# A change to a kernel

A Trainium2 kernel in raw Bass. Each change is traced through the code before it is run; then its result is given, and at the end why.

## The inputs

From the reference program:

~~~python
D_MODEL = 1024
BATCH = 1
SEQ = 256
DEPTH = 1
DEC_BATCH = 8
DEC_SEQ = 1
PAST_LEN = 2048
PAGE_SIZE = 128
N_META = 16
D_RNN = D_MODEL
N_GATE_BLOCKS = 16
GATE_BW = D_RNN // N_GATE_BLOCKS
CONV_W = 4
LRU_C = 8.0
N_HEADS = 16
HEAD_DIM = 64
N_KV = 2
GROUP = N_HEADS // N_KV
D_ATTN = N_HEADS * HEAD_DIM
D_KV = N_KV * HEAD_DIM
WINDOW = 128
BLOCK = 128
OFF_Q = D_RNN
OFF_K = OFF_Q + D_ATTN
OFF_V = OFF_K + D_KV
OFF_GR = OFF_V + D_KV
OFF_GA = OFF_GR + D_RNN
D_IN = OFF_GA + D_ATTN
D_MIX = D_RNN + D_ATTN
N_EXPERTS = 32
TOP_K = 4
D_FF = D_MODEL
SWIGLU_LIMIT = 7.0
SWIGLU_ALPHA = 1.702
MOE_BLOCK = 128
EPS = 1e-6
kernel_name = "hawk_swa_sink_moe_step"
_drawn_inputs = setup_inputs
def setup_inputs(seed: int = 0) -> dict:
    key = jax.random.key(seed)
    ks = jax.random.split(key, 28)
    f32 = jnp.float32
    def nrm(k, shape, scale):
        return jax.random.normal(k, shape, f32) * scale
    w_buf = min(WINDOW, PAST_LEN)
    a0 = jax.random.uniform(ks[15], (DEPTH, D_RNN), f32, 0.9, 0.999)
    return {
        "x_prompt": nrm(ks[0], (BATCH, SEQ, D_MODEL), 1.0),
        "x_sample": nrm(ks[1], (DEC_BATCH, DEC_SEQ, D_MODEL), 1.0),
        "cache_k": nrm(ks[2], (DEPTH, DEC_BATCH, w_buf, N_KV, HEAD_DIM), 1.0),
        "cache_v": nrm(ks[3], (DEPTH, DEC_BATCH, w_buf, N_KV, HEAD_DIM), 1.0),
        "state_conv": nrm(ks[4], (DEPTH, DEC_BATCH, CONV_W - 1, D_RNN), 1.0),
        "state_h": nrm(ks[5], (DEPTH, DEC_BATCH, D_RNN), 0.5),
        "meta_tokens": nrm(ks[6], (N_META, D_MODEL), 1.0),
        "norm_mix": 1.0 + nrm(ks[7], (DEPTH, D_MODEL), 0.02),
        "w_in": nrm(ks[8], (DEPTH, D_MODEL, D_IN), D_MODEL ** -0.5),
        "conv_w": nrm(ks[9], (DEPTH, CONV_W, D_RNN), CONV_W ** -0.5),
        "conv_b": nrm(ks[10], (DEPTH, D_RNN), 0.01),
        "w_rg": nrm(ks[11], (DEPTH, N_GATE_BLOCKS, GATE_BW, GATE_BW), GATE_BW ** -0.5),
        "b_rg": nrm(ks[12], (DEPTH, D_RNN), 0.01),
        "w_ig": nrm(ks[13], (DEPTH, N_GATE_BLOCKS, GATE_BW, GATE_BW), GATE_BW ** -0.5),
        "b_ig": nrm(ks[14], (DEPTH, D_RNN), 0.01),
        "lru_lambda": jnp.log(a0) - jnp.log1p(-a0),
        "attn_sinks": nrm(ks[16], (DEPTH, N_HEADS), 0.5),
        "w_out": nrm(ks[17], (DEPTH, D_MIX, D_MODEL), D_MIX ** -0.5),
        "norm_ffn": 1.0 + nrm(ks[18], (DEPTH, D_MODEL), 0.02),
        "w_router": nrm(ks[19], (DEPTH, D_MODEL, N_EXPERTS), D_MODEL ** -0.5),
        "b_router": nrm(ks[20], (DEPTH, N_EXPERTS), 0.01),
        "w_up": nrm(ks[21], (DEPTH, N_EXPERTS, D_MODEL, 2 * D_FF), D_MODEL ** -0.5),
        "b_up": nrm(ks[22], (DEPTH, N_EXPERTS, 2 * D_FF), 0.01),
        "w_down": nrm(ks[23], (DEPTH, N_EXPERTS, D_FF, D_MODEL), D_FF ** -0.5),
        "b_down": nrm(ks[24], (DEPTH, N_EXPERTS, D_MODEL), 0.01),
        "norm_final": 1.0 + nrm(ks[25], (D_MODEL,), 0.02),
    }
def setup_inputs(seed=0):
    import zlib
    import numpy as np
    out = dict(_drawn_inputs(seed))
    spreads = {}
    factors = {'b_rg': 25.01, 'b_ig': 12.166, 'b_up': 8.0, 'b_down': 8.0, 'norm_final': 7.877}
    for name, (base, spread) in spreads.items():
        noise = np.random.default_rng([zlib.crc32(name.encode()), seed]).standard_normal(out[name].shape)
        drawn = base * np.exp(spread * noise) if base else spread * noise
        out[name] = __import__('jax').numpy.asarray(drawn.astype(out[name].dtype))
    for name, factor in factors.items():
        out[name] = (out[name] * factor).astype(out[name].dtype)
    return out
~~~

## The kernel

This version passes the check below. Parts that the changes do not touch are left out, as marked.

~~~python
from collections import namedtuple
from contextlib import ExitStack
import numpy as np
import concourse.bass as bass
from concourse import mybir
F32 = mybir.dt.float32
BF16 = mybir.dt.bfloat16
I32 = mybir.dt.int32
U32 = mybir.dt.uint32
ALU = mybir.AluOpType
ACT = mybir.ActivationFunctionType
AX = mybir.AxisListType
P = 128
D = 1024
KB = D // P
# ... lines 16 to 24 left out
PAD = CONV_W - 1
N_HEADS, HEAD, N_KV = 16, 64, 2
GROUP = N_HEADS // N_KV
WINDOW = 128
OFF_Q, OFF_K = D, 2 * D
OFF_GR = OFF_K + 2 * N_KV * HEAD
OFF_GA = OFF_GR + D
# ... lines 32 to 37 left out
PAIRS = E_N // 2
ROUNDS = -(-NT // CAP)
NB = 512
RING = 8
SLOT = 4096
UP_LOADS = KB
PAIR_LOADS = UP_LOADS + KB // 2
# ... lines 45 to 49 left out
N_WIN, N_WOUT = len(W_IN_ORDER), D * 2 // P // 2
# ... lines 51 to 80 left out
    c[:, C_TRI:C_TRIO] = row < np.arange(P)
    c[:, C_TRIO:C_SEL] = row < np.arange(TRIO) % 32
    c[:, C_SEL:C_SL2] = row % E_N == np.arange(E_N)
    for kv in range(N_KV):
        head = GROUP * kv + 2 * (row[:, 0] % 64 // 16) + row[:, 0] // 64
        c[:, C_SL2 + kv] = np.array(SLOPES)[head]
        c[:, C_OH2 + N_HEADS * kv:C_OH2 + N_HEADS * (kv + 1)] = head[:, None] == np.arange(N_HEADS)
    head = row[:, 0] % N_HEADS
    c[:, C_SLD] = np.array(SLOPES)[head]
    c[:, C_OHD:C_END] = head[:, None] == np.arange(N_HEADS)
    return c
WIDE = 10
EXTRA = (2, 3)
WIDE_SLOT = {0: 4, 1: 5, 4: 6, 5: 7, 6: 0, 7: 1, 8: 2, 9: 3}
ORDER = (6, 7, 0, 1, 2, 3, 4, 5)
def trunk_slot(n):
    return (n + HALF - 1) % HALF
def ring_place(n):
    slot = ORDER[n % RING]
# ... lines 100 to 106 stand in the diff
mult_ready drive_ready rnn_gated bias_step score_done biased rowmax negmax sink_exp exp_done denom rden p_scaled
pt_done pt_evac_a pt_evac_v pv_done pv_evac qd_ready dsc_done dsc_ready dst_done
q2_ready d_p_tr d_p_ready q2_p_tr q2_p_ready d_pv_done d_pv_ready q2_pv_done q2_pv_ready sinkcol_step
x_biased x_negmax x_sink_exp x_exp x_scaled attn_gated wout_used final_added x2_ready
split_copy split_sub h2_tr logits_done negtop top_exp selb_ready rank_done flag_ready cast_ready gather_oh weight_oh
gather_done xt_ready up_done glu_ready lin_ready sig_ready gated_ready y_ready ytr_done yt_ready gwt_tr
gwt_ready yd_ready combine_done added ring_used window_stored
y_final stored router_step lru_step x_step
""".split()
def program(nc, c_in, vec_cols, x_cols, conv_states, h_states, gate_w, key_cols, cache_k, cache_v, state_conv, w_in,
            attn_sinks, w_out, w_router, b_router, w_up, b_up,
            w_down, b_down, norm_final,
            y_prompt, y_sample, new_k_p, new_v_p, new_k_s, new_v_s, new_conv_s, conv_cols, h_cols):
    ctx = ExitStack()
    with ctx:
        def sb(name, shape, dt=F32):
            return ctx.enter_context(nc.sbuf_tensor(name, shape, dt))
        s = namedtuple("Semaphores", SEMS)(*[ctx.enter_context(nc.semaphore(n)) for n in SEMS])
        ring_full = [ctx.enter_context(nc.semaphore(f"ring_full{i}")) for i in range(RING)]
        block_full = [ctx.enter_context(nc.semaphore(f"block_full{i}")) for i in range(HALF)]
        bank = [ctx.enter_context(nc.psum_tensor(f"bank{i}", [P, NB], F32)) for i in range(8)]
        ring = sb("ring", [P, RING, SLOT])
        blocks = ring[:, 0:RING // 2, :].rearrange("p a b -> p (a b)").rearrange("p (a b) -> p a b", a=HALF)
        x_tok = sb("x_tok", [P, 2, D])
        x_tail = sb("x_tail", [P, NB])
        h_tok = sb("h_tok", [P, 3, D])
        keep = sb("keep", [P, C_KEEP])
        ident, iota = keep[:, C_ID:C_ID + P], keep[:, C_IOTA:C_KEEP]
        bias_parts = sb("bias_parts", [3 * E_N, 3 * D], BF16)
# ... lines 136 to 142 left out
        NRM, CW, CB, BR, BI, LAM, NFF = 0, 8, 40, 48, 56, 64, 72
# ... lines 144 to 146 left out
        stat = sb("stat", [P, 16])
# ... lines 148 to 154 left out
        h_tail = sb("h_tail", [P, D], BF16)
# ... lines 156 to 196 left out
        assert o <= MOE + 2 * SLOT
# ... lines 198 to 200 left out
        y_e, o = at(0, [1, D])
        y_t, o = at(o, [KB, P])
        yd, o = at(o, [1, D])
        glu, o = at(o, [2, COLS])
        lin, o = at(o, [2, COLS])
        assert o == SLOT
# ... lines 207 to 225 left out
        extra1, o = at(MOE, [1, SLOT])
        extra0, o = at(o, [1, SLOT])
        extra = (extra0[:, 0, :], extra1[:, 0, :])
        extra_full = (s.extra_full0, s.extra_full1)
        norm_b, norm_t, junk = extra0[:, 0, 0:D], extra0[:, 0, D:D + NB], extra1[:, 0, :]
        parts = h_tok[:, :, :].rearrange("p a d -> p (a d)").bitcast(BF16).rearrange("p (t i d) -> p t i d", t=2, i=3)
# ... lines 232 to 246 left out
        bias_in = upper[0:3 * E_N, pair_at:pair_at + 3 * D]
        wg = h_tok[:, 0, :].rearrange("p (a j c) -> p a j c", a=2, j=KB)
        kc_t = h_tok[:, 2, :].rearrange("p (b c) -> p b c", b=B_S)
# ... lines 250 to 257 left out
        def combined_bank(unit, last):
            return bank[(0, 1, 2, 3, 6)[unit] if last else 6 + unit % 2]
        block = ctx.enter_context(nc.Block())
        @block.sync
        def _(eng):
            eng.dma_start(vec[:, :], vec_cols).then_inc(s.rows_loaded, 16)
            for half, sem in enumerate((s.xa_loaded, s.xb_loaded)):
                k = slice(KB // 2 * half, KB // 2 * (half + 1))
                eng.dma_start(x_raw[:, k, :], x_cols[:, k, :]).then_inc(sem, 16)
            for n in range(TRUNK):
# ... lines 268 to 274 left out
                elif n == 4:
                    eng.dma_start(kc_t[:, :, :], key_cols).then_inc(s.keys_loaded, 16)
                    eng.dma_start(vc[:, :, :], cache_v[0].rearrange("b r k d -> r b (k d)")).then_inc(s.cache_loaded, 16)
                elif n == HALF:
                    eng.dma_start(wr[:, :, :], w_router[0].rearrange("(k p) e -> p k e", p=P)).then_inc(s.router_loaded, 16)
                    eng.dma_start(br[:, :], b_router.to_broadcast([P, E_N])).then_inc(s.router_loaded, 16)
                elif n == 20:
                    eng.wait_ge(s.window_stored, 16 * 10)
                    eng.wait_ge(s.kd_ready, 2)
                    eng.dma_start(x_res[:, :, :], x_cols[:, :, N_META:T]).then_inc(s.x_loaded, 16)
                    eng.wait_ge(s.lru_step, 2 * KB + 3)
                    for part in range(3):
                        eng.dma_start(bias_in[E_N * part:E_N * (part + 1), 0:2 * D], b_up[0]).then_inc(s.bias_loaded, 16)
                        eng.dma_start(bias_in[E_N * part:E_N * (part + 1), 2 * D:], b_down[0]).then_inc(s.bias_loaded, 16)
                if n >= HALF:
                    eng.wait_ge(s.proj_done, 2 * (n - HALF) + 2)
                src = w_in[n] if n < N_WIN else w_out[n - N_WIN]
                eng.dma_start(blocks[:, trunk_slot(n), :], src).then_inc(block_full[trunk_slot(n)], 16)
                if n == 10:
                    eng.wait_ge(s.kvtok_ready, 6)
                    eng.wait_ge(s.cache_loaded, 16)
                    first = L - WINDOW - P
                    for tok, new, win in ((kt4, new_k_p, new_k_s), (vt, new_v_p, new_v_s)):
                        w = tok.rearrange("p t (k r) -> p t k r", k=N_KV)
                        out = new[0, 0]
                        for kv in range(N_KV):
                            eng.dma_start(out[0:P - first, kv, :], w[first:P, 1, kv, 0:HEAD]).then_inc(s.window_stored, 16)
# ... lines 302 to 313 stand in the diff
            eng.wait_ge(s.bias_step, 5)
            eng.wait_ge(s.rnn_gated, 4)
            eng.wait_ge(s.staged, 2)
            for n in range(2 * PAIR_LOADS):
                pos = n % WIDE
                if pos in EXTRA:
                    dst, full = extra[EXTRA.index(pos)], extra_full[EXTRA.index(pos)]
                else:
                    dst, full = ring[:, WIDE_SLOT[pos], :], ring_full[WIDE_SLOT[pos]]
                if n >= WIDE:
                    eng.wait_ge(s.ring_used, n - WIDE + 1)
                elif pos not in EXTRA and WIDE_SLOT[pos] < RING // 2:
                    eng.wait_ge(s.wout_used, 2 * WIDE_SLOT[pos] + 2)
                expert_dma(n // PAIR_LOADS, n, dst, full)
            for n in range(2 * PAIR_LOADS):
                slot = ring_place(n)[0]
                eng.wait_ge(s.ring_used, 2 * PAIR_LOADS + n - (WIDE if n < RING else RING) + 1)
                expert_dma(2 + n // PAIR_LOADS, n, ring[:, slot, :], ring_full[slot])
                if n == RING:
                    scale = norm_final.rearrange("(o d) -> o d", o=1)
                    eng.dma_start(norm_b, scale.to_broadcast([P, D])).then_inc(s.fnorm_loaded, 16)
                    for half in range(2):
                        eng.dma_start(norm_t[64 * half:64 * half + 64, :],
                                      scale[:, NB * half:NB * (half + 1)].to_broadcast([64, NB])).then_inc(s.fnorm_loaded, 16)
            with eng.Fori(2, PAIRS // 2) as it:
                for n in range(2 * PAIR_LOADS):
                    slot = ring_place(n)[0]
                    eng.wait_ge(s.ring_used, 2 * PAIR_LOADS * it + (n - RING + 1))
                    expert_dma(2 * it + n // PAIR_LOADS, n, ring[:, slot, :], ring_full[slot])
            eng.wait_ge(s.flag_ready, 1)
            more = eng.value_load(flag[0:1, 0:1], min_val=0, max_val=1)
            with eng.If(more > 0):
                with eng.Fori(1, ROUNDS) as rnd:
                    with eng.Fori(0, PAIRS // 2) as it:
                        for n in range(2 * PAIR_LOADS):
                            slot = ring_place(n)[0]
                            eng.wait_ge(s.ring_used, PAIR_LOADS * PAIRS * rnd + 2 * PAIR_LOADS * it + (n - RING + 1))
                            expert_dma(2 * it + n // PAIR_LOADS, n, ring[:, slot, :], ring_full[slot])
# ... lines 352 to 362 stand in the diff
        def _(eng):
            eng.memset(ones[:, :], 1.0).then_inc(s.zeroed, 1)
            eng.memset(ones_f, 1.0).then_inc(s.zeroed, 1)
            eng.memset(xr[:, :, 0:PAD], 0.0).then_inc(s.zeroed, 1)
            eng.memset(q_t[:, :, 0:N_META], 0.0).then_inc(s.zeroed, 1)
            eng.memset(m_t[:, 0:KB, 0:N_META], 0.0).then_inc(s.zeroed, 1)
            eng.memset(q2z[:, :, :], 0.0).then_inc(s.zeroed, 1)
            eng.memset(qdz[:, :, :], 0.0).then_inc(s.zeroed, 1)
            eng.memset(p_2[:, KEYS2:P + 32], 0.0).then_inc(s.zeroed, 1)
            eng.memset(xt[:, :, :], 0.0).then_inc(s.zeroed, 1)
            eng.memset(x_tail[:, :], 0.0).then_inc(s.zeroed, 1)
            for j in range(KB):
                eng.wait_ge(s.gate_evac, 3 * j + 3)
                eng.wait_ge(s.ix_ready, j)
                eng.tensor_tensor(b_t[:, j, :], b_t[:, j, :], xc[:, j, :], ALU.mult).then_inc(s.ix_ready, 1)
            eng.wait_ge(s.xr_ready, KB)
            eng.tensor_copy(conv_out[:, :, :], xr[:, :, L:PAD + T]).then_inc(s.staged, 1)
            eng.wait_ge(s.ix_ready, KB)
            eng.wait_ge(s.lru_step, 2 * KB + 3)
# ... lines 382 to 387 left out
            def split(m):
                cols = slice(P * m, P * (m + 1))
                for i in range(2):
# ... lines 391 to 395 left out
                    eng.tensor_tensor(rs[:, :, :], rs[:, :, :] if i else x_tok[:, :, cols], parts[:, :, i, cols],
# ... lines 397 to 402 left out
            eng.wait_ge(s.rstd_ready, 1)
            for i in range(3):
                eng.tensor_copy(rp[:, i, 0:3], rr[:, 0:3] if i else stat[:, 9:12]).then_inc(s.rp_step, 1)
                eng.wait_ge(s.rp_step, 3 * i + 1)
                r = slice(0, TRIO - (0, 8, 40)[i])
                eng.tensor_copy(rt[r, 0:1], rp[r, i, 2:3]).then_inc(s.rp_step, 1)
                eng.tensor_tensor(rr[:, 0:3], rr[:, 0:3] if i else stat[:, 9:12], rp[:, i, 0:3], ALU.subtract)\
                   .then_inc(s.rp_step, 1)
                eng.wait_ge(s.rp_step, 3 * i + 3)
            split(KB - 1)
        @block.scalar
        def _(eng):
            act = eng.activation
            eng.wait_ge(s.consts_set, 2)
            act(stat[:, 12:13], eps[:, :], ACT.Sqrt)
            eng.dma_start(keep[:, :], c_in[:, 0:C_KEEP]).then_inc(s.consts_loaded, 16)
            eng.wait_ge(s.rows_loaded, 16)
            for half, sem in enumerate((s.xa_loaded, s.xb_loaded)):
                eng.wait_ge(sem, 16)
                for k in range(KB // 2 * half, KB // 2 * (half + 1), 2):
                    act(xn[:, k, :], x_raw[:, k, :], ACT.Copy, scale=vec[:, NRM + k:NRM + k + 1]).then_inc(s.xn_a, 1)
            act(sq[:, 0:KB // 2, :], x_raw[:, 0:KB // 2, :], ACT.Square).then_inc(s.sq_done, 1)
            eng.wait_ge(s.sum_done, 1)
            act(rstd_b, bank[7][:, 0:T], ACT.Sqrt, bias=eps[:, :], scale=1.0 / D).then_inc(s.root, 1)
            eng.wait_ge(s.sp_in, 1)
            act(sm[:, 8:16], sm[:, 0:8], ACT.Exp).then_inc(s.sp_exp, 1)
            def evac(n, dst, **kw):
                eng.wait_ge(s.proj_done, n + 1)
                return act(dst, proj_bank(n)[:, 0:dst.shape[-1]], kw.pop("func", ACT.Copy), **kw)
            def gate_evacs(j):
                eng.wait_ge(s.gate_done, 2 * j + 1)
                act(a_t[:, j, :], bank[4][:, 0:T], ACT.Sigmoid, bias=vec[:, BR + j:BR + j + 1]).then_inc(s.gate_evac, 1)
                eng.wait_ge(s.gate_done, 2 * j + 2)
                for h in range(2):
                    here, there = slice(64 * h, 64 * h + 64), slice(64 - 64 * h, 128 - 64 * h)
                    act(b_t[there, j, :], bank[5][here, 0:T], ACT.Sigmoid, bias=vec[here, BI + j:BI + j + 1])\
                        .then_inc(s.gate_evac, 1)
            eng.wait_ge(s.zeroed, 3)
            for j in range(KB):
                evac(BLK_XR + j, xr[:, j, PAD:PAD + T]).then_inc(s.xr_ready, 1)
                act(xc[:, j, :], proj_bank(BLK_XR + j)[:, 0:T], ACT.Identity, bias=vec[:, CB + j:CB + j + 1],
                    scale=vec[:, CW + 8 * PAD + j:CW + 8 * PAD + j + 1]).then_inc(s.proj_evac, 1)
# ... lines 445 to 450 left out
            eng.dma_start(new_conv_s, state_conv[0, :, 1:PAD, :]).then_inc(s.stored, 16)
            for cache, new in ((cache_k, new_k_s), (cache_v, new_v_s)):
                eng.dma_start(new[0, :, 0:WINDOW - 1], cache[0, :, 1:WINDOW]).then_inc(s.stored, 16)
            def attention_exp(j):
                for p in range(2):
# ... lines 456 to 458 left out
                    act(sm[:, col + 4:col + 6], sm[:, col + 2:col + 4], ACT.Exp, bias=sinks[:, h:h + 1])\
                        .then_inc(s.sink_exp, 1)
                    buf = probs[:, 2 * (j % 2) + p, :]
                    for i, (lo, hi) in enumerate(((0, P), (P, 3 * P))):
                        act(buf[:, lo:hi], buf[:, lo:hi], ACT.Exp, bias=sm[:, col + 2 + i:col + 3 + i],
                            accum_out=sm[:, col + i:col + i + 1]).then_inc(s.exp_done, 1)
            def extra_exp(n, buf, width):
                col = 32 + 6 * n
                eng.wait_ge(s.x_negmax, n + 1)
                act(sm[:, col + 2:col + 3], sm[:, col + 1:col + 2], ACT.Exp, bias=snk[:, n:n + 1])\
                    .then_inc(s.x_sink_exp, 1)
                act(buf[:, 0:width], buf[:, 0:width], ACT.Exp, bias=sm[:, col + 1:col + 2],
                    accum_out=sm[:, col:col + 1]).then_inc(s.x_exp, 1)
            for n in range(BLK_Q, 2 * N_WIN):
                st, j = n - ATT, (n - BLK_Q) % KB
                if n < BLK_GR:
                    evac(n, q_t[:, j, N_META:T], scale=HEAD ** -0.5).then_inc(s.proj_evac, 1)
# ... lines 476 to 479 left out
                else:
                    if j == 0:
                        eng.wait_ge(s.staged, 1)
                        eng.wait_ge(s.conv_ready, KB)
                        eng.dma_start(conv_cols, conv_out[:, :, :]).then_inc(s.stored, 16)
# ... lines 485 to 487 left out
                elif n < BLK_Q + 3:
# ... lines 489 to 491 left out
                    for i in range(4 * (j - 1), 4 * (j - 1) + 4):
                        act(tanh_t[:, i, :], a_t[:, i, :], ACT.Tanh, scale=decay[:, i:i + 1]).then_inc(s.tanh_ready, 1)
                        eng.wait_ge(s.tanh_ready, i + 1)
                        act(a_t[:, i, :], a_t[:, i, :], ACT.Exp, scale=decay[:, KB + i:KB + i + 1]).then_inc(s.decay_ready, 1)
                if n == BLK_Q + 3:
                    eng.wait_ge(s.var_ready, KB)
                    act(tanh_t[:, :, :], tanh_t[:, :, :], ACT.Sqrt).then_inc(s.mult_ready, 1)
# ... lines 499 to 539 left out
            act(stat[:, 13:14], eps[:, :], ACT.Sqrt)
            eng.wait_ge(s.staged, 2)
            eng.dma_start(h_cols, h_out[:, :, :]).then_inc(s.stored, 16)
            def exponentials():
                for t in range(3):
                    n = P if t < 2 else TRIO
                    eng.wait_ge(s.negtop, 1)
                    act(ex[0:n, t, :], lg[0:n, t, 0:E_N], ACT.Exp, bias=ntop[0:n, t:t + 1]).then_inc(s.top_exp, 1)
            eng.wait_ge(s.zeroed, 10)
            eng.wait_ge(s.stored, 16 * 5)
            for m in range(KB):
                tb, cols, half = bank[2 + m % 2], slice(P * m, P * (m + 1)), m // (KB // 2)
                eng.wait_ge(s.h2_tr, m + 1)
                for t in range(3):
                    n = P if t < 2 else TRIO
                    act(parts[0:n, t % 2, 2 - t // 2, cols], tb[0:n, P * t:P * (t + 1)], ACT.Square, accum_out=ss[0:n, t, m:m + 1])\
                        .then_inc(s.squares, 1)
                both = tb[:, 0:2 * P].rearrange("p (t c) -> p t c", t=2)
                act(x_tok[:, :, cols], both, ACT.Copy)
                if m == KB - 1:
                    eng.wait_ge(s.sumsq, 1)
                    act(stat[:, 6:9], stat[:, 0:3], ACT.Sqrt, bias=eps[:, :], scale=1.0 / D).then_inc(s.root, 1)
# ... lines 562 to 576 left out
            def yd_copy(q, c):
                if c == 0:
                    eng.wait_ge(s.combine_done, 5 * q)
                eng.wait_ge(s.ring_used, PAIR_LOADS * q + (UP_LOADS + 2 * c + 2))
                act(yd[:, NB * c:NB * (c + 1)], bank[4 + c][:, :], ACT.Copy).then_inc(s.yd_ready, 1)
            def sigmoid(q, n):
# ... lines 583 to 587 left out
                act(sig[:, n % 2, :], glu[:, n % 2, :], ACT.Sigmoid, scale=ALPHA).then_inc(s.sig_ready, 1)
            def rrow_copy(q):
                eng.wait_ge(s.rrow_done, q + 1)
                act(rrow, bank[2][:, 0:P], ACT.Copy).then_inc(s.rrow_ready, 1)
            def xe_copy(q, half):
                eng.wait_ge(s.gather_done, 2 * q + (half + 1))
                for i in range(4):
                    j = 4 * half + i
                    ins = act(xe[:, j, :], bank[half][:, P * i:P * (i + 1)], ACT.Copy, scale=vec[:, NFF + j:NFF + j + 1])
# ... lines 597 to 624 left out
            with eng.Fori(1, PAIRS // 2 - 1) as it:
                for u in range(2):
                    pair(2 * it + u, True)
                    yd_copies(2 * it + u)
            pair(PAIRS - 2, True)
            yd_copies(PAIRS - 2)
            pair(PAIRS - 1, False)
            more = eng.value_load(flag[0:1, 0:1], min_val=0, max_val=1)
            with eng.If(more > 0):
                with eng.Fori(PAIRS // 2, PAIRS // 2 * ROUNDS) as it:
                    for u in range(2):
                        yd_copies(2 * it + u - 1)
                        rrow_copy(2 * it + u)
                        xe_copy(2 * it + u, 0)
                        xe_copy(2 * it + u, 1)
                        pair(2 * it + u, False)
                eng.wait_ge(s.combine_done, 5 * (PAIRS * ROUNDS - 1))
                eng.wait_ge(s.ring_used, PAIR_LOADS * PAIRS * ROUNDS)
            act(stat[:, 14:15], eps[:, :], ACT.Sqrt)
            def square(step, x, n, col):
                eng.wait_ge(s.final_added, step + 1)
                act(junk[0:n, NB * step:NB * (step + 1)], x, ACT.Square, accum_out=stat[0:n, col:col + 1])\
                    .then_inc(s.squares, 1)
            yd_copy(PAIRS - 1, 0)
            yd_copy(PAIRS - 1, 1)
# ... lines 650 to 669 stand in the diff
            def keep_warm(n, b):
                for _ in range(n):
                    mm(b[:, :], ones[:, :], ones[:, 0:1].to_broadcast([P, NB]), start=True, stop=True)
            eng.wait_ge(s.zeroed, 1)
            keep_warm(22, bank[7])
            def norm_sum():
                eng.wait_ge(s.sq_add, 3)
                eng.wait_ge(s.zeroed, 2)
                mm(bank[7][:, 0:T], ones_f, ssum, start=True, stop=True).then_inc(s.sum_done, 1)
                eng.wait_ge(s.consts_loaded, 16)
            def scores(j):
                eng.wait_ge(s.proj_evac, BLK_Q + j - 1)
                eng.wait_ge(s.zeroed, 4)
                eng.wait_ge(s.kd_ready, 2)
                eng.wait_ge(s.biased, 2 * j)
                kv = j // 4
                for lo, n in ((0, P), (P, 2 * P)):
                    for p in range(2):
                        h = slice(64 * p, 64 * p + 64)
# ... lines 689 to 709 left out
            def after_kv():
                eng.wait_ge(s.kv_evac, 2)
                for i in range(2):
                    for t, (lo, n) in enumerate(TILES):
                        tr = eng.transpose(bank[6 + i][0:n, P * t:P * (t + 1)], kv_t[:, i, lo:lo + n], ident)
                    tr.then_inc(s.kv_tr, 1)
            def keys_major():
                eng.wait_ge(s.kvtok_ready, 6)
                for kv in range(N_KV):
                    for t, (lo, n) in enumerate(TILES):
# ... lines 720 to 753 left out
            def last_p():
# ... lines 755 to 757 left out
                eng.wait_ge(s.zeroed, 8)
                tr = eng.transpose(bank[4][0:64, 3 * P:4 * P], p_2[:, P:P + 64], ident)
                tr.then_inc(s.q2_p_tr, 1)
            def sample_pv():
                eng.wait_ge(s.d_p_ready, 1)
                eng.wait_ge(s.q2_p_ready, 3)
                eng.wait_ge(s.newkv_loaded, 16)
# ... lines 765 to 822 left out
            eng.wait_ge(s.zeroed, 10)
# ... lines 824 to 861 left out
            def biases(n0, n1, b0):
                for n in range(n0, n1):
                    mm(bank[b0 + n - n0][:, :], chosen[:, :], bias_parts[:, NB * n:NB * (n + 1)],
# ... lines 865 to 889 left out
            def slot_rows(q, b):
                eng.wait_ge(s.gather_oh, q + 1)
                eng.wait_ge(s.rp_step, 9)
# ... lines 893 to 897 left out
                m.then_inc(s.rrow_done, 1)
# ... lines 899 to 908 left out
                return m
            def gather_half(q, half):
                if half == 0:
                    slot_rows(q, 2)
                gather(q, range(4 * half, 4 * half + 4), half).then_inc(s.gather_done, 1)
            def combine(q, unit, last=False):
                if unit == 0:
                    eng.wait_ge(s.gwt_ready, q + 1)
                    eng.wait_ge(s.yd_ready, 2 * q + (1 if last else 2))
                elif unit == 4 and last:
                    eng.wait_ge(s.yd_ready, 2 * q + 2)
                elif unit >= 2 and not last:
                    eng.wait_ge(s.added, 5 * q + (unit - 1))
                b = combined_bank(unit, last)
                if unit < 4:
                    lo, c = P * (unit // 2), unit % 2
                    m = mm(b[:, :], gw_t[:, lo:lo + P], yd[:, NB * c:NB * (c + 1)], start=True, stop=True)
                else:
                    for c in range(2):
# ... lines 928 to 933 stand in the diff
                    tr = eng.transpose(bank[6 + half][:, P * i:P * (i + 1)],
                                       y_e[:, P * (4 * half + i):P * (4 * half + i + 1)], ident)
                tr.then_inc(s.ytr_done, 1)
            def full(u, i, it):
                n = PAIR_LOADS * u + i
                if isinstance(it, int) and it == 0:
                    pos, turn = n % WIDE, n // WIDE
                    if pos in EXTRA:
                        eng.wait_ge(extra_full[EXTRA.index(pos)], 16 * (turn + 1))
                        return extra[EXTRA.index(pos)]
                    eng.wait_ge(ring_full[WIDE_SLOT[pos]], 16 * (turn + 1))
                    return ring[:, WIDE_SLOT[pos], :]
                slot, turn = ring_place(n)
                eng.wait_ge(ring_full[slot], 48 * it + 16 * turn)
                return ring[:, slot, :]
            def pair(q, u, it, pq, pipelined, first=False, last=False):
                if first:
                    keep_warm(5, bank[7])
                    slot_rows(q, 5)
                    gather(q, (0, 1), 6).then_inc(s.first_gather, 1)
                    gather(q, (2, 3), 7).then_inc(s.gather_done, 1)
                else:
                    eng.wait_ge(s.y_ready, 4 * q)
                    eng.wait_ge(s.xe_ready, 2 * q)
                    biases(0, 4, 0)
                for i in range(UP_LOADS):
                    h = i // 4
                    w = full(u, i, it).rearrange("p (k e c) -> p k e c", k=2, e=2)
                    for kk in range(2):
# ... lines 963 to 969 left out
                        for n in range(2):
                            for e in range(2):
                                m = mm(bank[2 * h + n][64 * e:64 * e + 64, :], xe[:, k, 64 * e:64 * e + 64],
                                       w[:, kk, e, NB * n:NB * (n + 1)], start=False, stop=(k == KB - 1),
# ... lines 974 to 979 left out
                        combine(q - 1, i - 1)
                    if i == UP_LOADS - 2:
                        if pipelined and not first:
                            eng.wait_ge(s.added, 5 * q)
                        y_rows(q, 0)
                        eng.wait_ge(s.weight_oh, q + 1)
                        eng.wait_ge(s.yd_ready, 2 * q)
                        if first:
                            eng.wait_ge(s.flag_ready, 1)
                        for t in range(3):
                            n = P if t < 2 else B_S
                            tr = eng.transpose(bank[4][:, P * t:P * t + n], gw[u][0:n, t, :], ident[0:n, 0:n])
                        tr.then_inc(s.gwt_tr, 1)
                eng.wait_ge(s.gwt_ready, q + 1)
                biases(4, 6, 4)
                for i in range(4):
                    c, half = divmod(i, 2)
                    if c == 0:
# ... lines 998 to 1012 stand in the diff
            pair(0, 0, 0, 0, True, first=True)
            pair(1, 1, 0, 1, True)
            with eng.Fori(1, PAIRS // 2 - 1) as it:
                for u in range(2):
                    pair(2 * it + u, u, it, 2 * it + u, True)
            pair(PAIRS - 2, 0, PAIRS // 2 - 1, PAIRS - 2, True)
            pair(PAIRS - 1, 1, PAIRS // 2 - 1, PAIRS - 1, True, last=True)
            for unit in LAST_ORDER[1:]:
                combine(PAIRS - 1, unit, True)
            eng.wait_ge(s.flag_ready, 1)
            more = eng.value_load(flag[0:1, 0:1], min_val=0, max_val=1)
            with eng.If(more > 0):
                with eng.Fori(1, ROUNDS) as rnd:
                    with eng.Fori(0, PAIRS // 2) as i2:
                        for u in range(2):
                            it = PAIRS // 2 * rnd + i2
                            q = 2 * it + u
                            eng.wait_ge(s.added, 5 * q)
                            gather_half(q, 0)
                            gather_half(q, 1)
                            pair(q, u, it, 2 * i2 + u, False)
# ... lines 1034 to 1036 left out
        def _(eng):
            eng.memset(stat[:, :], 1.0).then_inc(s.consts_set, 1)
            eng.memset(eps[:, :], EPS).then_inc(s.consts_set, 1)
            eng.memset(ss[:, :, :], 1.0)
            eng.wait_ge(s.rows_loaded, 16)
            for half, sem in enumerate((s.xa_loaded, s.xb_loaded)):
# ... lines 1043 to 1049 left out
            for step, n in enumerate((KB // 2, KB // 4)):
                if step:
                    eng.wait_ge(s.sq_add, step)
# ... lines 1053 to 1055 left out
            eng.wait_ge(s.root, 1)
# ... lines 1057 to 1067 left out
            def stepper(sem):
                done = 0
                def step(ins):
# ... lines 1071 to 1074 left out
                return step
            lam = vec[:, LAM:LAM + KB]
            v = [sm[:, 16 + 8 * i:24 + 8 * i] for i in range(5)]
            step = stepper(s.sp_step)
            step(eng.tensor_scalar(v[0], lam, -1.0, None, ALU.mult))
            step(eng.tensor_tensor(v[1], v[0], lam, ALU.min))
# ... lines 1081 to 1083 left out
            step(eng.tensor_scalar(v[1], e, 2.0, None, ALU.add))
            step(eng.reciprocal(v[1], v[1]))
            step(eng.tensor_tensor(v[1], v[1], e, ALU.mult))
            step(eng.tensor_tensor(v[2], v[1], v[1], ALU.mult))
            step(eng.tensor_scalar(v[3], v[2], 1.0 / 17, None, ALU.mult))
            for k in range(7, 0, -1):
                step(eng.scalar_tensor_tensor(out=v[3], in0=v[3], scalar=1.0 / (2 * k + 1), in1=v[2],
                                              op0=ALU.add, op1=ALU.mult))
            step(eng.scalar_tensor_tensor(out=v[3], in0=v[3], scalar=1.0, in1=v[1], op0=ALU.add, op1=ALU.mult))
            step(eng.tensor_scalar(v[0], v[0], 0.0, LRU_C, ALU.max, ALU.mult))
            step(eng.scalar_tensor_tensor(out=decay[:, 0:KB], in0=v[3], scalar=2 * LRU_C, in1=v[0],
                                          op0=ALU.mult, op1=ALU.add))
            step(eng.tensor_scalar(decay[:, KB:2 * KB], decay[:, 0:KB], -1.0, None, ALU.mult))
            for i in range(2):
                eng.wait_ge(s.kv_tr, i + 1)
                src = bank[6 + i][:, 0:3 * P].rearrange("p (t k d) -> p t k d", t=3, k=N_KV)
                for dup in range(2 - i):
                    dst = (kt4.rearrange("p t (k r d) -> p t k r d", k=N_KV, r=2)[:, :, :, dup, :] if i == 0
                           else vt.rearrange("p t (k d) -> p t k d", k=N_KV))
                    eng.tensor_copy(dst[:, 0:2], src[:, 0:2]).then_inc(s.kvtok_ready, 1)
                    eng.tensor_copy(dst[0:TAIL, 2], src[0:TAIL, 2]).then_inc(s.kvtok_ready, 1)
            eng.wait_ge(s.state_loaded, 32)
            n = 0
            for j in range(KB):
                eng.wait_ge(s.proj_evac, BLK_XR + j - 1)
                old = sdec[:, j, :].rearrange("p (b r) -> p b r", r=PAD)
                for i in range(PAD):
# ... lines 1111 to 1115 left out
                    ins = eng.scalar_tensor_tensor(out=xc[:, j, L:T], in0=old[:, :, i], scalar=w, in1=xc[:, j, L:T],
# ... lines 1117 to 1131 left out
            eng.wait_ge(s.router_loaded, 32)
            eng.tensor_tensor(wr[:, :, :], wr[:, :, :], vec[:, NFF:NFF + KB].unsqueeze(2).to_broadcast([P, KB, E_N]),
                              ALU.mult).then_inc(s.wr_scaled, 1)
            for n, c in enumerate((C_OH2, C_OH2 + N_HEADS, C_OHD)):
# ... lines 1136 to 1222 left out
            for j in range(KB):
                attention_bias(j)
                if j == 3:
                    eng.wait_ge(s.proj_evac, BLK_Q + KB - 2)
                    eng.wait_ge(s.zeroed, 7)
# ... lines 1228 to 1271 left out
            eng.wait_ge(s.zeroed, 10)
# ... lines 1273 to 1285 left out
            eng.wait_ge(s.squares, 3 * KB)
            eng.tensor_reduce(stat[:, 0:3], ss[:, :, :], AX.X, ALU.add).then_inc(s.sumsq, 1)
            eng.wait_ge(s.root, 2)
            eng.reciprocal(stat[:, 9:12], stat[:, 6:9]).then_inc(s.rstd_ready, 1)
            eng.wait_ge(s.rstd_ready, 1)
            height = (P, P, TRIO)
            for t, n in enumerate(height):
                ins = eng.scalar_tensor_tensor(out=lg[0:n, t, 0:E_N], in0=lg_bank[t][0:n, 0:E_N],
                                               scalar=stat[0:n, 9 + t:10 + t], in1=br[0:n, :], op0=ALU.mult, op1=ALU.add)
            router_step(ins)
            for t, n in enumerate(height):
# ... lines 1297 to 1300 left out
            for t, n in enumerate(height):
# ... lines 1302 to 1327 left out
            def add(q, last=False):
                eng.wait_ge(s.added, 5 * q)
                for step, unit in enumerate(LAST_ORDER if last else range(5)):
                    eng.wait_ge(s.combine_done, 5 * q + (step + 1))
                    x = x_tok[:, unit // 2, NB * (unit % 2):NB * (unit % 2 + 1)] if unit < 4 else x_tail[:, :]
                    eng.tensor_tensor(x, x, combined_bank(unit, last)[:, :], ALU.add).then_inc(s.added, 1)
            def gating(q):
                def clamp(n):
                    if n % 2 == 0:
                        eng.wait_ge(s.up_done, 2 * q + (n // 2 + 1))
                    else:
                        eng.wait_ge(s.ring_used, PAIR_LOADS * q + 4 * (n // 2 + 1))
# ... lines 1340 to 1359 left out
            def xe_scale(q, pq):
                eng.wait_ge(s.rrow_ready, q + 1)
                eng.wait_ge(s.xt_ready, 2 * q + 2)
                eng.tensor_tensor(xe[:, :, :], xe[:, :, :], rrow.unsqueeze(1).to_broadcast([P, KB, P]), ALU.mult)\
                   .then_inc(s.xe_ready, 1)
                eng.wait_ge(s.ring_used, PAIR_LOADS * (q - 1) + (UP_LOADS + 1))
                eng.tensor_copy(chosen[:, :].rearrange("p (e c) -> p e c", e=2),
                                pick[:, bass.ds(2 * pq, 2)].unsqueeze(2).to_broadcast([3 * E_N, 2, CAP]))\
                   .then_inc(s.xe_ready, 1)
            def first_xe(blocks, b):
                for j in blocks:
                    ins = eng.scalar_tensor_tensor(out=xe[:, j, :], in0=bank[b][:, P * (j % 4):P * (j % 4 + 1)],
# ... lines 1372 to 1377 left out
            eng.wait_ge(s.rrow_done, 1)
            eng.tensor_copy(rrow, bank[5][:, 0:P]).then_inc(s.rrow_ready, 1)
            eng.wait_ge(s.first_gather, 1)
            eng.wait_ge(s.rrow_ready, 1)
# ... lines 1382 to 1402 left out
            with eng.Fori(1, PAIRS // 2 - 1) as it:
                for u in range(2):
                    q = 2 * it + u
# ... lines 1406 to 1421 left out
                            add(q - 1, True)
                            one_hots(q, u, 2 * i2 + u, iota[:, bass.ds(CAP * rnd, CAP)], True)
                            xe_scale(q, 2 * i2 + u)
                            gating(q)
                eng.wait_ge(s.combine_done, 5 * PAIRS * ROUNDS)
                eng.wait_ge(s.added, 5 * (PAIRS * ROUNDS - 1))
            def half_sum(t):
                eng.wait_ge(s.squares, 3 * KB + t + 1)
                col = (5, 15)[t]
                eng.tensor_scalar(stat[:, col:col + 1], stat[:, t:t + 1], 1.0 / D, EPS, ALU.mult, ALU.add)\
                   .then_inc(s.sumsq, 1)
            eng.wait_ge(s.fnorm_loaded, 48)
            eng.wait_ge(s.added, 5 * (PAIRS - 1))
            for step, unit in enumerate(LAST_ORDER):
                eng.wait_ge(s.combine_done, 5 * (PAIRS - 1) + step + 1)
                t, cols = unit // 2, slice(NB * (unit % 2), NB * (unit % 2 + 1))
                x = x_tok[:, t, cols] if unit < 4 else x_tail[:, :]
                eng.tensor_tensor(x, x, combined_bank(unit, True)[:, :], ALU.add).then_inc(s.final_added, 1)
# ... lines 1440 to 1448 stand in the diff
                    eng.tensor_copy(rr[0:B_S, 0:1], stat[64:TRIO, 2:3]).then_inc(s.sumsq, 1)
# ... lines 1450 to 1460 stand in the diff
                                         op0=ALU.mult, op1=ALU.mult).then_inc(s.y_final, 1)
INPUTS = ["cache_k", "cache_v", "state_conv", "w_in", "attn_sinks",
          "w_out", "w_router", "b_router", "w_up", "b_up", "w_down", "b_down", "norm_final"]
OUTPUTS = [("y_prompt", (1, SEQ, D)), ("y_sample", (B_S, 1, D)),
           ("new_k_prompt", (1, 1, WINDOW, N_KV, HEAD)), ("new_v_prompt", (1, 1, WINDOW, N_KV, HEAD)),
           ("new_k_sample", (1, B_S, WINDOW, N_KV, HEAD)), ("new_v_sample", (1, B_S, WINDOW, N_KV, HEAD)),
           ("new_conv_sample", (B_S, PAD - 1, D)), ("conv_cols", (P, KB, PAD + B_S)), ("h_cols", (P, KB, 1 + B_S))]
def columns(rows):
    return rows.reshape(rows.shape[0], KB, P).transpose(2, 1, 0)
def packed(name, a):
    if name == "w_in":
        k = a[0].reshape(KB, P, -1)
        return np.stack([k[:, :, c:c + COLS].transpose(1, 0, 2).reshape(P, BLOCK) for c in W_IN_ORDER])
    if name == "w_out":
        return a[0].reshape(2 * KB, P, N_WOUT, P).transpose(2, 1, 0, 3).reshape(N_WOUT, P, BLOCK)
    if name == "w_up":
        return a[0].reshape(PAIRS, 2, 4, 2, P, 2, D).transpose(0, 5, 2, 4, 3, 1, 6).reshape(PAIRS, KB, P, SLOT)
    if name == "w_down":
        return a[0].reshape(PAIRS, 2, 2, 4, P, 2, NB).transpose(0, 5, 2, 4, 3, 1, 6).reshape(PAIRS, KB // 2, P, SLOT)
    return a
def kernel(**inputs):
# ... lines 1482 to 1492 left out
    arrays["in_conv_states"] = np.ascontiguousarray(columns(inputs["state_conv"][0].reshape(B_S * PAD, D)))
# ... lines 1494 to 1503 left out
    y_prompt, y_sample, k_p, v_p, k_s, v_s, conv_s, conv_cols, h_cols = (result["out_" + n] for n, _ in OUTPUTS)
    conv_rows = conv_cols.transpose(2, 1, 0).reshape(PAD + B_S, D)
    h_rows = h_cols.transpose(2, 1, 0).reshape(1 + B_S, D)
    conv_s = np.concatenate([conv_s, conv_rows[PAD:].reshape(B_S, 1, D)], axis=1)[None]
    return (y_prompt, y_sample, k_p, v_p, conv_rows[0:PAD].reshape(1, 1, PAD, D), h_rows[0:1].reshape(1, 1, D),
            k_s, v_s, conv_s, h_rows[1:].reshape(1, B_S, D))
~~~

## The check

Each version is built for the chip and then run in the instruction-level simulator with its race detector on. The run must end, and the outputs must be finite and agree with the reference within bounds. A version can fail by a data race, a semaphore race, a deadlock, NaN or inf, wrong values, a read of memory that it has not written, or a refusal by the build. The simulator fills memory that was never written with NaN and refuses most reads of bytes that still belong to an earlier tile.

## Change 1, to the kernel above

~~~diff
--- before.py
+++ after.py
@@ -100,7 +100,7 @@
     return slot, n // RING + (slot in (WIDE_SLOT[0], WIDE_SLOT[1]))
 SEMS = """
 xa_loaded xb_loaded x_loaded consts_loaded tables_loaded rows_loaded state_loaded wgate_loaded keys_loaded bias_loaded
-extra_full0 extra_full1 fnorm_loaded router_loaded cache_loaded newkv_loaded zeroed consts_set squares sumsq rp_step half_full rrow_done rrow_ready xe_ready
+extra_full0 extra_full1 fnorm_loaded router_loaded cache_loaded newkv_loaded zeroed consts_set squares sumsq rp_step half_full1 half_full2 half_full3 rrow_done rrow_ready xe_ready
 wr_scaled first_gather first_ready root rstd_ready xn_a xn_v sq_done sq_add sum_done y_scaled inv_ready h_ready kv_evac gates_sig proj_done
 proj_evac xr_ready kv_tr kvtok_ready kd_tr kd_ready conv_step conv_ready sp_in sp_exp
 sp_step gate_done gate_evac staged kc_ready decay_ready tanh_ready ix_ready var_ready
@@ -302,12 +302,13 @@
                             eng.dma_start(out[P - first:WINDOW, kv, :], w[0:TAIL_P, 2, kv, 0:HEAD]).then_inc(s.window_stored, 16)
                         eng.dma_start(win[0, :, WINDOW - 1], w[TAIL_P:TAIL, 2, :, 0:HEAD]).then_inc(s.window_stored, 16)
                     eng.dma_start(vc[0:1, :, :], vt[TAIL_P:TAIL, 2, :]).then_inc(s.newkv_loaded, 16)
+            half_full = (s.half_full1, s.half_full2, s.half_full3)
             def expert_dma(pq, n, dst, full):
                 i = n % PAIR_LOADS
                 src = w_up[pq, i] if i < UP_LOADS else w_down[pq, i - UP_LOADS]
-                if n == 2 * PAIR_LOADS - 1:
+                if n > 2 * PAIR_LOADS - 4:
                     eng.dma_start(dst[:, 0:SLOT // 2], src[:, 0:SLOT // 2]).then_inc(full, 16)
-                    eng.dma_start(dst[:, SLOT // 2:SLOT], src[:, SLOT // 2:SLOT]).then_inc(s.half_full, 16)
+                    eng.dma_start(dst[:, SLOT // 2:SLOT], src[:, SLOT // 2:SLOT]).then_inc(half_full[n - 2 * PAIR_LOADS + 3], 16)
                 else:
                     eng.dma_start(dst, src).then_inc(full, 16)
             eng.wait_ge(s.attn_gated, KB)
@@ -352,11 +353,13 @@
             eng.wait_ge(s.y_final, 3)
             eng.dma_start(y_prompt[0, 0:P, NB:D], h_tok[:, 0, NB:D]).then_inc(s.stored, 16)
             eng.wait_ge(s.y_final, 4)
-            eng.dma_start(y_prompt[0, P:2 * P, NB:D], h_tok[:, 1, NB:D]).then_inc(s.stored, 16)
-            eng.wait_ge(s.y_final, 5)
             for half in range(2):
                 eng.dma_start(y_sample[:, 0, NB * half:NB * (half + 1)], h_tok[64 * half:64 * half + B_S, 2, 0:NB])\
                    .then_inc(s.stored, 16)
+            eng.wait_ge(s.y_scaled, 1)
+            eng.dma_start(y_prompt[0, 0:P, 0:NB], h_tok[:, 0, 0:NB]).then_inc(s.stored, 16)
+            eng.wait_ge(s.y_final, 5)
+            eng.dma_start(y_prompt[0, P:2 * P, NB:D], h_tok[:, 1, NB:D]).then_inc(s.stored, 16)
             eng.wait_ge(s.stored, 16 * (5 + 6))
             eng.wait_ge(s.window_stored, 16 * 10)
         @block.gpsimd
@@ -650,20 +653,21 @@
             square(0, x_tok[:, 0, 0:NB], P, 0)
             square(1, x_tok[:, 1, 0:NB], P, 1)
             square(2, x_tail[0:TRIO, :], TRIO, 2)
-            for t in range(2):
-                square(3 + t, x_tok[:, t, NB:D], P, 3 + t)
-                eng.wait_ge(s.sumsq, 2 + t)
-                eng.wait_ge(s.squares, 3 * KB + 4 + t)
-                act(stat[:, 6 + t:7 + t], stat[:, 3 + t:4 + t], ACT.Sqrt, bias=stat[:, (5, 15)[t]:(6, 16)[t]],
-                    scale=1.0 / D).then_inc(s.root, 1)
+            square(3, x_tok[:, 0, NB:D], P, 3)
+            eng.wait_ge(s.sumsq, 2)
+            eng.wait_ge(s.squares, 3 * KB + 4)
+            act(stat[:, 6:7], stat[:, 3:4], ACT.Sqrt, bias=stat[:, 5:6], scale=1.0 / D).then_inc(s.root, 1)
             eng.wait_ge(s.sumsq, 6)
             act(stat[0:TRIO, 8:9], stat[0:TRIO, 2:3], ACT.Sqrt, bias=eps[0:TRIO, :], scale=1.0 / D).then_inc(s.root, 1)
+            square(4, x_tok[:, 1, NB:D], P, 4)
+            eng.wait_ge(s.squares, 3 * KB + 5)
+            act(stat[:, 7:8], stat[:, 4:5], ACT.Sqrt, bias=stat[:, 15:16], scale=1.0 / D).then_inc(s.root, 1)
             for t in range(2):
                 eng.wait_ge(s.y_final, t + 1)
-                eng.wait_ge(s.rstd_ready, t + 2)
+                eng.wait_ge(s.rstd_ready, 2 * t + 2)
                 act(h_tok[:, t, 0:NB], h_tok[:, t, 0:NB], ACT.Copy, scale=stat[:, 9 + t:10 + t]).then_inc(s.y_scaled, 1)
-                eng.wait_ge(s.y_scaled, t + 1)
-                eng.dma_start(y_prompt[0, P * t:P * (t + 1), 0:NB], h_tok[:, t, 0:NB]).then_inc(s.stored, 16)
+            eng.wait_ge(s.y_scaled, 2)
+            eng.dma_start(y_prompt[0, P:2 * P, 0:NB], h_tok[:, 1, 0:NB]).then_inc(s.stored, 16)
         @block.tensor
         def _(eng):
             mm = eng.matmul
@@ -928,6 +932,7 @@
                         m = mm(b[64 * c:64 * c + 64, :], gw_t[:, 2 * P:2 * P + 64], yd[:, NB * c:NB * (c + 1)],
                                start=True, stop=True)
                 m.then_inc(s.combine_done, 1)
+            half_full = (s.half_full1, s.half_full2, s.half_full3)
             def y_rows(q, half):
                 eng.wait_ge(s.y_ready, 4 * q + (2 * half + 2))
                 for i in range(4):
@@ -998,15 +1003,15 @@
                         eng.wait_ge(s.yt_ready, 2 * q + (half + 1))
                     w = full(u, UP_LOADS + i, it).rearrange("p (f e n) -> p f e n", f=4, e=2)
                     for f in range(4):
-                        if u == 1 and i == 3 and f == 2:
-                            eng.wait_ge(s.half_full, 16 * it + 16)
+                        if u == 1 and i and f == 2:
+                            eng.wait_ge(half_full[i - 1], 16 * it + 16)
                         if i == 0 and f == 3:
                             y_rows(q, 1)
                         for e in range(2):
                             m = mm(bank[4 + c][64 * e:64 * e + 64, :], y_t[:, 4 * half + f, 64 * e:64 * e + 64],
                                    w[:, f, e, :], start=False, stop=(half == 1 and f == 3), skip_group_check=True)
                     m.then_inc(s.ring_used, 1)
-                    if last and i == 2:
+                    if last and i == 1:
                         combine(q, 0, True)
                     elif i in (1, 2) and pipelined and not last:
                         gather_half(q + 1, i - 1)
@@ -1440,9 +1445,8 @@
                 if step < 2:
                     eng.wait_ge(s.final_added, step + 1)
                     eng.tensor_tensor(h_tok[:, t, cols], x, norm_b[:, cols], ALU.mult).then_inc(s.y_final, 1)
-                    if step == 0:
-                        half_sum(0)
                 elif step == 2:
+                    half_sum(0)
                     half_sum(1)
                 elif step == 3:
                     eng.wait_ge(s.squares, 3 * KB + 3)
@@ -1450,11 +1454,11 @@
                     eng.tensor_copy(rr[64:TRIO, 0:1], stat[0:B_S, 2:3]).then_inc(s.sumsq, 1)
                     eng.wait_ge(s.sumsq, 5)
                     eng.tensor_tensor(stat[0:TRIO, 2:3], stat[0:TRIO, 2:3], rr[0:TRIO, 0:1], ALU.add).then_inc(s.sumsq, 1)
-            for t in range(3):
+            for step, t in enumerate((0, 2, 1)):
                 n = height[t]
-                eng.wait_ge(s.root, t + 3)
+                eng.wait_ge(s.root, step + 3)
                 eng.reciprocal(stat[0:n, 9 + t:10 + t], stat[0:n, 6 + t:7 + t]).then_inc(s.rstd_ready, 1)
-                eng.wait_ge(s.rstd_ready, t + 2)
+                eng.wait_ge(s.rstd_ready, step + 2)
                 out, x, scale = ((h_tok[0:n, 2, 0:NB], x_tail[0:n, :], norm_t[0:n, :]) if t == 2
                                  else (h_tok[:, t, NB:D], x_tok[:, t, NB:D], norm_b[:, NB:D]))
                 eng.scalar_tensor_tensor(out=out, in0=x, scalar=stat[0:n, 9 + t:10 + t], in1=scale,
~~~

### Trace

1. Hunks in diff order.
- `SEMS`: `half_full` becomes `half_full1`, `half_full2` and `half_full3`, two more semaphores.
- `expert_dma`: loads with `n > 2 * PAIR_LOADS - 4` are split in two DMAs, the second on `half_full[n - 2 * PAIR_LOADS + 3]`.
- Sync tail: stores reordered, and the first half of prompt tile 0 moves here behind `y_scaled`.
- Scalar tail: the root for stat column 8 goes before `square(4)` and the root for column 7. One store remains on this queue.
- Tensor: tuple `half_full`; the mid-slot wait covers i = 1, 2, 3; the last pair's `combine(q, 0, True)` moves from i = 2 to i = 1.
- Vector tail: `half_sum(0)` moves to step 2, and the final loop runs t = 0, 2, 1.

2. Indices of the split loads. `PAIR_LOADS` = 8 + 4 = 12, so the split covers n = 21, 22, 23, with index n - 21 = 0, 1, 2. On the tensor side n = 12u + 8 + i, and u = 1 with i = 1, 2, 3 gives 21, 22, 23 and `half_full[i - 1]` = 0, 1, 2. The indices agree. The view `(f e n)` with f = 4 has f = 2 at element 2·2·512 = 2048 = `SLOT // 2`. The first two f values read the half counted by `full`, and the wait stands before the first read of the other half.

3. Counts. Each semaphore gets 16 per run of 24 loads. The wait is `16 * it + 16`: it = 0 gives 16, it = 3 gives 64, it = 7 gives 128. In the overflow rounds `it = PAIRS // 2 * rnd + i2` continues this. `full` still gets 16 per load. The Trainium skill's DMA page warns that two DMAs in flight on one semaphore can satisfy a wait early. Can that happen here? Each position has its own semaphore, and the next increment comes from a load issued 24 later, behind a `ring_used` wait that needs n = 21..23 consumed. The PE increments `ring_used` for such a load only after its half wait, so it cannot.

4. First run, wide slots. n = 21 has pos 1, n = 22 pos 2, n = 23 pos 3; the last two sit in `extra0` and `extra1`. `full` waits 16·(2+1) = 48 on `extra_full`, where n = 2, 12, 22 (or 3, 13, 23) give 48. The extras are `[P, SLOT]`, so both half slices are legal. Who overwrites `extra0` next? `norm_b` is loaded at second-batch n = 8, behind ring_used ≥ 24 + 8 - 8 + 1 = 25. Load 22 was the 23rd consumed, with both halves waited for. `junk` in `extra1` is written only in the tail. No overwrite hazard results.

5. Earlier combine in the last pair, q = 15. At i = 1 the PE issues `m.then_inc(s.ring_used, 1)`, reaching 12q + 10, and then `combine(q, 0, True)` waits `gwt_ready` 16 and `yd_ready` 2q + 1 = 31. Can ACT deliver 31 without later PE work? `yd_copy(PAIRS - 1, 0)` waits `combine_done` 75, which is all of pair 14's units, issued during the up loads. It also waits ring_used ≥ 12q + 8 + 0 + 2 = 12q + 10, just reached. Before it ACT runs `pair(PAIRS - 1, False)`, whose body is left out. The printed PE consumers of its results, `yt_ready` 2q + 1 and 2q + 2 and `gwt_ready`, are already behind the PE at i = 1. The printed lines give no cycle.

6. Is bank 0 free at i = 1? `combined_bank(0, True)` is `bank[0]`, which held up-projection columns. `y_rows(q, 1)` at i = 0 waits `y_ready` 4q + 4, so the gating that reads banks 0..3 is complete. The start matmul clears bits in bank 0 only, while the open sums for i = 2, 3 live in bank 5. Bank 4 is closed with `stop` at half 1, f = 3, and is read by ACT while the PE waits for `yd_ready` 31. No bank is shared.

7. The Vector engine may now do step 0 while loads i = 2, 3 are still multiplied. It adds into `x_tok[:, 0, 0:NB]` from bank 0 and writes `h_tok[:, 0, 0:NB]`. `parts` aliases `h_tok`, so is a gather still reading? The last pair takes `if last and i == 1` and the `elif` demands `not last`, so none is issued. If the flag is set, the vector queue goes through its If block before this tail. The remaining down matmuls read `y_t` and ring slots. `norm_b` is covered by `fnorm_loaded` 48. The access is ordered.

8. Sums in the tail. `sumsq` is 1 after the early reduce. At step 2 `half_sum(0)` gives 2 and `half_sum(1)` gives 3; step 3 gives 4, 5, 6 as before, and the self-wait on 5 still fits. ACT waits 2 before reading column 5, which only the first call satisfies, since vector updates come in queue order. Column 15 needs 3, and ACT has passed `wait_ge(s.sumsq, 6)` before that read. Squares: 24 + 4 for column 3 before its root, 24 + 5 for column 4.

9. Cross-waits between ACT and the Vector engine. `half_sum(1)` needs squares 26, from `square(1)`, which needs `final_added` 2, produced at step 1. Step 3 needs squares 27, from `square(2)`, which needs `final_added` 3. `square(3)` needs 4, incremented at step 3 before that step's wait. ACT's wait for `sumsq` 6 needs only step 3, and `square(4)` needs `final_added` 5 from step 4, which has no ACT wait of its own in the printed lines. No cycle appears.

10. Root order. Values 3, 4, 5 now mean columns 6, 8, 7. The vector loop waits `step + 3` for t = 0, 2, 1, reading columns 6, 8, 7. `rstd_ready` becomes 2, 3, 4, and the self-waits `step + 2` match. ACT waits `2 * t + 2`: t = 0 needs 2 (column 9), t = 1 needs 4 (column 10). Both are right; the old `t + 2` would have been one short for t = 1.

11. Stores. `y_final` is 1, 2 for the first halves, then 3 (t = 0), 4 (t = 2), 5 (t = 1). Sync sends `h_tok[:, 0, NB:D]` at 3, the sample rows in `h_tok[..., 2, 0:NB]` at 4, and `h_tok[:, 1, NB:D]` at 5. `y_scaled` 1 can only be tile 0's scaling, because ACT is FIFO. The ACT store of tile 1 follows a wait for 2. Completed stores: 5 earlier plus four prompt parts and two sample parts, matching `16 * (5 + 6)`. Sync's wait before `y_final` 5 needs ACT at t = 0, which depends on `y_final` 1 and `rstd_ready` 2, not on sync.

12. Legality and names. Column 15 as `stat[:, 15:16]` fits `[P, 16]`. Both engine blocks define the tuple before use. No printed line still uses `s.half_full`; the omitted lines are unseen.

13. Weighing. The riskiest new access is the early `combine` reading `yd` and overwriting bank 0. It is closed by `eng.wait_ge(s.yd_ready, 2 * q + (1 if last else 2))` and by the earlier `y_ready` wait in `y_rows(q, 1)`. The renumbered `root` and `rstd_ready` sequence agrees on both sides. No fault was found in the printed lines, so the forecast is a pass.

Verdict before the run: it passes the check (chance of passing: 91 in 100).

### Result

The version passed the check. It also gave the right result on a Trainium2 chip.

## Why change 1 passed

A near version failed with a semaphore race:

~~~text
SemaphoreRace: PE (I-3083) waits for semaphore $121 half_full >= 16, which can be met by SP (I-171) (incremented it to 16) and also by SP (I-177) (incremented it to 48): on hardware the wait may pass after either.
~~~

From that version to this one:

~~~diff
--- before.py
+++ after.py
@@ -101,5 +101,5 @@
 SEMS = """
 xa_loaded xb_loaded x_loaded consts_loaded tables_loaded rows_loaded state_loaded wgate_loaded keys_loaded bias_loaded
-extra_full0 extra_full1 fnorm_loaded router_loaded cache_loaded newkv_loaded zeroed consts_set squares sumsq rp_step half_full rrow_done rrow_ready xe_ready
+extra_full0 extra_full1 fnorm_loaded router_loaded cache_loaded newkv_loaded zeroed consts_set squares sumsq rp_step half_full1 half_full2 half_full3 rrow_done rrow_ready xe_ready
 wr_scaled first_gather first_ready root rstd_ready xn_a xn_v sq_done sq_add sum_done y_scaled inv_ready h_ready kv_evac gates_sig proj_done
 proj_evac xr_ready kv_tr kvtok_ready kd_tr kd_ready conv_step conv_ready sp_in sp_exp
@@ -303,4 +303,5 @@
                         eng.dma_start(win[0, :, WINDOW - 1], w[TAIL_P:TAIL, 2, :, 0:HEAD]).then_inc(s.window_stored, 16)
                     eng.dma_start(vc[0:1, :, :], vt[TAIL_P:TAIL, 2, :]).then_inc(s.newkv_loaded, 16)
+            half_full = (s.half_full1, s.half_full2, s.half_full3)
             def expert_dma(pq, n, dst, full):
                 i = n % PAIR_LOADS
@@ -308,5 +309,5 @@
                 if n > 2 * PAIR_LOADS - 4:
                     eng.dma_start(dst[:, 0:SLOT // 2], src[:, 0:SLOT // 2]).then_inc(full, 16)
-                    eng.dma_start(dst[:, SLOT // 2:SLOT], src[:, SLOT // 2:SLOT]).then_inc(s.half_full, 16)
+                    eng.dma_start(dst[:, SLOT // 2:SLOT], src[:, SLOT // 2:SLOT]).then_inc(half_full[n - 2 * PAIR_LOADS + 3], 16)
                 else:
                     eng.dma_start(dst, src).then_inc(full, 16)
@@ -932,4 +933,5 @@
                                start=True, stop=True)
                 m.then_inc(s.combine_done, 1)
+            half_full = (s.half_full1, s.half_full2, s.half_full3)
             def y_rows(q, half):
                 eng.wait_ge(s.y_ready, 4 * q + (2 * half + 2))
@@ -1003,5 +1005,5 @@
                     for f in range(4):
                         if u == 1 and i and f == 2:
-                            eng.wait_ge(s.half_full, 48 * it + 16 * i)
+                            eng.wait_ge(half_full[i - 1], 16 * it + 16)
                         if i == 0 and f == 3:
                             y_rows(q, 1)
~~~

The easiest place to break was the second half of the split down-projection loads. `if n > 2 * PAIR_LOADS - 4:` splits n = 21, 22 and 23. In the first batch these loads wait only for `ring_used` 12, 13 and 14, while the PE consumes them as the 22nd to 24th, so all three can be in flight together.

The near version counted them on one semaphore and waited `48 * it + 16 * i`, which is 16 at it = 0, i = 1. The message says that `half_full >= 16` can be met by I-171 (to 16) and also by I-177 (to 48). These are likely the second halves of loads 21 and 23. The DMA page of the Trainium skill states the rule: engines finish independently, so two DMAs in flight on one semaphore can fill a count before the first has landed. One semaphore per in-flight slot is needed where each load is waited for on its own.

Here `half_full[n - 2 * PAIR_LOADS + 3]` gives each load its own semaphore, and `eng.wait_ge(half_full[i - 1], 16 * it + 16)` waits on the matching one. The next increment of each comes 24 loads later; for n = 21 of the second batch it is issued behind `ring_used` 38, after load 21 was consumed as the 22nd. The kernel before the change split only n = 23, so the same spacing protected its single `half_full`.

The trace in hindsight. The forecast was right. Step 3 decided it: it raised the early satisfaction of a shared count and closed it with one semaphore per position and the `ring_used` wait behind each reuse; step 2 matched the indices on both engines. Recounted: `full` 48 on the extra slots, 12q + 10 and `yd_ready` 31 for the early combine, `stored` 5 + 6, and `rstd_ready` 2 and 4. Step 5 leaned on the `pair` and `gating` bodies, which are left out wholly or in part, and steps 7 and 9 on the order in `LAST_ORDER`, whose definition is left out. The pass settles, for the check, that the early combine and the new root order make no cycle or race; the given chip run had the right result.

To carry over. When a change splits more loads so that several second halves can be in flight together, check that each one waited for on its own has its own semaphore and that its next increment is ordered after the consumer's wait on the previous one, or after the increments which that wait counted.
